# A change to a kernel

A Trainium2 kernel in Tile for eight cores. Each change is traced through the code before it is run; then its result is given, and at the end why.

## The reference

~~~python
import math
import jax, jax.numpy as jnp
from jax import lax
import numpy as np
D_MODEL = 2048
BATCH = 1
SEQ = 256
DEPTH = 2
HEAD_DIM = 128
N_ATTN_HEADS = D_MODEL // (2 * HEAD_DIM)
N_CONV_GROUPS = D_MODEL // (2 * HEAD_DIM)
D_ATTN = N_ATTN_HEADS * HEAD_DIM
D_CONV = N_CONV_GROUPS * HEAD_DIM
D_MIX = D_ATTN + D_CONV
D_IN = 3 * D_ATTN + 3 * D_CONV
SPLIT_POINTS = (D_ATTN, 2 * D_ATTN, 3 * D_ATTN, 3 * D_ATTN + D_CONV, 3 * D_ATTN + 2 * D_CONV)
D_FF = 4 * D_MODEL
CONV_WIDTH = 3
DILATED_CONFIGS = ((128, 1), (512, 4), (2048, 16))
BAND_BLOCK = 128
ROPE_THETA = 10000.0
DEEPNORM_ALPHA = (2 * DEPTH) ** 0.25
DEEPNORM_BETA = (8 * DEPTH) ** -0.25
MOD_SCALE = 0.1
LN_EPS = 1e-5
RMS_EPS = 1e-6
NEG_INF = -1e30
kernel_name = "hymba_dilated_attn_shortconv_deepnorm_adaln"
def _layer_norm(x, g, b):
    xf = x.astype(jnp.float32)
    mu = jnp.mean(xf, axis=-1, keepdims=True)
    var = jnp.mean(jnp.square(xf - mu), axis=-1, keepdims=True)
    y = (xf - mu) * lax.rsqrt(var + LN_EPS) * g.astype(jnp.float32) + b.astype(jnp.float32)
    return y.astype(x.dtype)
def _group_rms_norm(x, g):
    b, s, d = x.shape
    xf = x.astype(jnp.float32).reshape(b, s, d // HEAD_DIM, HEAD_DIM)
    xf = xf * lax.rsqrt(jnp.mean(jnp.square(xf), axis=-1, keepdims=True) + RMS_EPS)
    return (xf.reshape(b, s, d) * g.astype(jnp.float32)).astype(x.dtype)
def _rotary(t):
    s, dh = t.shape[2], t.shape[3]
    inv_freq = ROPE_THETA ** (-jnp.arange(0, dh, 2, dtype=jnp.float32) / dh)
    ang = jnp.arange(s, dtype=jnp.float32)[:, None] * inv_freq[None, :]
    cos = jnp.concatenate([jnp.cos(ang), jnp.cos(ang)], axis=-1)
    sin = jnp.concatenate([jnp.sin(ang), jnp.sin(ang)], axis=-1)
    tf = t.astype(jnp.float32)
    t1, t2 = jnp.split(tf, 2, axis=-1)
    rot = jnp.concatenate([-t2, t1], axis=-1)
    return (tf * cos + rot * sin).astype(t.dtype)
def _dilated_branch(q, k, v, window, dilation):
    b, h, s, dh = q.shape
    span = window // dilation
    seg = s // dilation
    nblk = -(-seg // BAND_BLOCK)
    pad = nblk * BAND_BLOCK - seg
    def to_blocks(t):
        t = t.reshape(b, h, seg, dilation, dh).transpose(0, 1, 3, 2, 4)
        t = jnp.pad(t, ((0, 0), (0, 0), (0, 0), (0, pad), (0, 0)))
        return t.reshape(b, h, dilation, nblk, BAND_BLOCK, dh)
    def with_prev(t):
        prev = jnp.pad(t[:, :, :, :-1], ((0, 0), (0, 0), (0, 0), (1, 0), (0, 0), (0, 0)))
        return jnp.concatenate([prev, t], axis=4)
    qb = to_blocks(q)
    kk = with_prev(to_blocks(k))
    vv = with_prev(to_blocks(v))
    scores = jnp.einsum('bhrnqd,bhrnkd->bhrnqk', qb, kk,
                        preferred_element_type=jnp.float32) * (dh ** -0.5)
    qi = jnp.arange(BAND_BLOCK)[:, None]
    kj = jnp.arange(2 * BAND_BLOCK)[None, :]
    dist = BAND_BLOCK + qi - kj
    band = (dist >= 0) & (dist <= span)
    has_prev = (jnp.arange(nblk)[:, None, None] > 0) | (kj[None] >= BAND_BLOCK)
    valid = band[None] & has_prev
    scores = jnp.where(valid, scores, NEG_INF)
    lse = jax.nn.logsumexp(scores, axis=-1)
    probs = jnp.exp(scores - lse[..., None])
    out = jnp.einsum('bhrnqk,bhrnkd->bhrnqd', probs, vv.astype(jnp.float32))
    out = out.reshape(b, h, dilation, nblk * BAND_BLOCK, dh)[:, :, :, :seg]
    out = out.transpose(0, 1, 3, 2, 4).reshape(b, h, s, dh)
    lse = lse.reshape(b, h, dilation, nblk * BAND_BLOCK)[..., :seg]
    lse = lse.transpose(0, 1, 3, 2).reshape(b, h, s)
    return out, lse
def _dilated_mixture(q, k, v):
    outs, lses = [], []
    for window, dilation in DILATED_CONFIGS:
        o, l = _dilated_branch(q, k, v, window, dilation)
        outs.append(o)
        lses.append(l)
    weights = jax.nn.softmax(jnp.stack(lses, axis=0), axis=0)
    return jnp.sum(weights[..., None] * jnp.stack(outs, axis=0), axis=0)
def _causal_short_conv(h, w):
    s = h.shape[1]
    hp = jnp.pad(h, ((0, 0), (CONV_WIDTH - 1, 0), (0, 0)))
    return sum(w[i] * hp[:, i:i + s] for i in range(CONV_WIDTH))
def setup_float32(seed: int = 0) -> dict:
    key = jax.random.key(0)
    ks = jax.random.split(key, 16)
    f32 = jnp.float32
    col_scale = jnp.ones((D_IN,), f32).at[2 * D_ATTN:3 * D_ATTN].set(DEEPNORM_BETA)
    return {
        "x": jax.random.normal(ks[0], (BATCH, SEQ, D_MODEL), f32),
        "c": jax.random.normal(ks[1], (BATCH, D_MODEL), f32),
        "w_in": jax.random.normal(ks[2], (DEPTH, D_MODEL, D_IN), f32) * (D_MODEL ** -0.5) * col_scale,
        "conv_w": jax.random.normal(ks[3], (DEPTH, CONV_WIDTH, D_CONV), f32) * (CONV_WIDTH ** -0.5),
        "mix_norm_g": 1.0 + 0.02 * jax.random.normal(ks[4], (DEPTH, D_MIX), f32),
        "w_out": jax.random.normal(ks[5], (DEPTH, D_MIX, D_MODEL), f32) * (D_MIX ** -0.5) * DEEPNORM_BETA,
        "w_mod": jax.random.normal(ks[6], (DEPTH, D_MODEL, 6 * D_MODEL), f32) * (D_MODEL ** -0.5) * MOD_SCALE,
        "b_mod": 0.01 * jax.random.normal(ks[7], (DEPTH, 6 * D_MODEL), f32),
        "ln1_g": 1.0 + 0.02 * jax.random.normal(ks[8], (DEPTH, D_MODEL), f32),
        "ln1_b": 0.01 * jax.random.normal(ks[9], (DEPTH, D_MODEL), f32),
        "w_ff1": jax.random.normal(ks[10], (DEPTH, D_MODEL, D_FF), f32) * (D_MODEL ** -0.5) * DEEPNORM_BETA,
        "w_ff2": jax.random.normal(ks[11], (DEPTH, D_FF, D_MODEL), f32) * (D_FF ** -0.5) * DEEPNORM_BETA,
        "ln2_g": 1.0 + 0.02 * jax.random.normal(ks[12], (DEPTH, D_MODEL), f32),
        "ln2_b": 0.01 * jax.random.normal(ks[13], (DEPTH, D_MODEL), f32),
    }
def reference_float32(x, c, w_in, conv_w, mix_norm_g, w_out, w_mod, b_mod,
              ln1_g, ln1_b, w_ff1, w_ff2, ln2_g, ln2_b):
    b, s, _ = x.shape
    cond = jax.nn.silu(c)
    def heads(t):
        return t.reshape(b, s, N_ATTN_HEADS, HEAD_DIM).transpose(0, 2, 1, 3)
    for l in range(DEPTH):
        mod = cond @ w_mod[l] + b_mod[l]
        sh1, sc1, g1, sh2, sc2, g2 = jnp.split(mod[:, None, :], 6, axis=-1)
        u = x * (1.0 + sc1) + sh1
        proj = u @ w_in[l]
        q, k, v, gate_b, gate_c, h_in = jnp.split(proj, SPLIT_POINTS, axis=-1)
        attn = _dilated_mixture(_rotary(heads(q)), _rotary(heads(k)), heads(v))
        attn = attn.transpose(0, 2, 1, 3).reshape(b, s, D_ATTN).astype(x.dtype)
        conv = gate_b * _causal_short_conv(gate_c * h_in, conv_w[l])
        mixed = _group_rms_norm(jnp.concatenate([attn, conv], axis=-1), mix_norm_g[l])
        x = _layer_norm(DEEPNORM_ALPHA * x + (1.0 + g1) * (mixed @ w_out[l]), ln1_g[l], ln1_b[l])
        u = x * (1.0 + sc2) + sh2
        ff = jnp.square(jax.nn.relu(u @ w_ff1[l])) @ w_ff2[l]
        x = _layer_norm(DEEPNORM_ALPHA * x + (1.0 + g2) * ff, ln2_g[l], ln2_b[l])
    return x
_drawn_inputs = setup_float32
def setup_float32(seed=0):
    import zlib
    import numpy as np
    out = dict(_drawn_inputs(seed))
    spreads = {}
    factors = {'mix_norm_g': 5.493, 'ln1_b': 3.199, 'ln2_b': 3.284}
    for name, (base, spread) in spreads.items():
        noise = np.random.default_rng([zlib.crc32(name.encode()), seed]).standard_normal(out[name].shape)
        drawn = base * np.exp(spread * noise) if base else spread * noise
        out[name] = __import__('jax').numpy.asarray(drawn.astype(out[name].dtype))
    for name, factor in factors.items():
        out[name] = (out[name] * factor).astype(out[name].dtype)
    return out
def setup_inputs():
    return {k: jnp.asarray(v).astype(jnp.bfloat16) for k, v in setup_float32(0).items()}
def reference(**inputs):
    out = reference_float32(**{k: v.astype(jnp.float32) for k, v in inputs.items()})
    return jax.tree.map(lambda v: v.astype(jnp.bfloat16), out)
~~~

## The kernel

This version passes the check below. Parts that the changes do not touch are left out, as marked.

~~~python
import math
import numpy as np
import concourse.bass as bass
from concourse import mybir
BF = mybir.dt.bfloat16
F32 = mybir.dt.float32
ALU = mybir.AluOpType
ACTF = mybir.ActivationFunctionType
ALL8 = ("core_a", "core_b", "hbm")
GROUPS = [list(range(8))]
D = 2048
S = 256
T = 128
L = 2
HD = 128
ALPHA = float((2 * L) ** 0.25)
LN_EPS = 1e-5
RMS_EPS = 1e-6
SCALE = HD ** -0.5
NEG = -1e30
NSLOT = 12
HOLDS = {"m00": 33, "m01": 37, "v00": 38, "r00": 78, "u00": 84, "r01": 89, "u01": 93, "m10": 108, "v10": 113, "m11": 117, "v11": 124}
MAXOUT = 4
PW = 2 * (T + 2) + 4
def input_shard_spec():
    return {
        "x": (None, None, ALL8),
        "w_in": (None, None, "core_a"),
        "mix_norm_g": (None, ALL8),
        "w_out": (None, None, ALL8),
        "ln1_g": (None, ALL8),
        "ln1_b": (None, ALL8),
        "w_ff1": (None, None, ALL8),
        "w_ff2": (None, ALL8, None),
    }
def _tables():
# ... lines 37 to 47 left out
    ident = np.eye(128)
    rot = np.zeros((128, 128))
    for j in range(64):
        rot[j + 64, j] = -1.0
        rot[j, j + 64] = 1.0
    bm_t = np.concatenate([ident, rot, cos, sin], axis=1)
    sel = np.zeros((8, 128, 4))
    for r in range(8):
        a = 1.0 if r < 4 else 0.0
        e = math.sqrt(RMS_EPS)
        sel[r] = [a, 1 - a, a * e, (1 - a) * e]
    return f.astype(np.float32), bm_t.astype(np.float32), sel.astype(np.float32)
def kernel(tc, ins, outs):
    import ml_dtypes
# ... lines 62 to 68 left out
    ET = mybir.EngineType
# ... lines 70 to 79 left out
    ):
        st1 = const.tile([20, 256], BF, name="st1")
        st2 = const.tile([16, 256], BF, name="st2")
        tb = const.tile([128, 768], BF, name="tb")
        xt = const.tile([128, 2, 256], BF, name="xt")
        selt = const.tile([128, 4], F32, name="selt")
        gb = const.tile([128, D], BF, name="gb")
        tf = const.tile([128, 384], F32, name="tf")
        nc.sync.dma_start(out=st1[0:8, :], in_=ins["c"][0, :].rearrange("(k c) -> k c", k=8))
        nc.scalar.dma_start(out=tb[:, 0:256], in_=b_dram[:, 0:256])
        bview = ins["b_mod"][:, :].flatten().rearrange("(v r c) -> v r c", v=12, r=8)
        nc.scalar.dma_start(out=st1[8:20, :].unsqueeze(1), in_=bview[:, bass.ds(pid, 1), :])
        nc.scalar.dma_start(out=xt[:], in_=ins["x"][0].rearrange("(h p) d -> p h d", p=128))
        nc.scalar.preload_act_table_set("natural_log_exp_and_others")
        for i, n in enumerate(("ln1_g", "ln1_b")):
# ... lines 95 to 100 left out
        nc.gpsimd.dma_start(out=selt[:], in_=sel_dram[bass.ds(pid * 128, 128), :])
        ident = tb[:, 0:128]
        rotm = tb[:, 128:256]
        cos = tb[:, 256:512]
        sin = tb[:, 512:768]
        bm = [tf[:, 0:128], tf[:, 128:384]]
        am, cm, esc, ebi = (selt[:, i : i + 1] for i in range(4))
        ones = const.tile([128, 128], BF, name="ones")
        nc.vector.memset(ones[:], 1.0)
        zz = const.tile([128, 512], BF, name="zz")
        nc.vector.memset(zz[:], 0.0)
        def warm(n):
            pw = pst.tile([128, 512], F32, name="st")
            for _ in range(n):
                nc.tensor.matmul(pw[:], ones[:], zz[:], start=True, stop=True)
        sgn = const.tile([128, 2], BF, name="sgn")
        nc.vector.memset(sgn[:, 0:1], -1.0 / D)
        nc.vector.memset(sgn[:, 1:2], 1.0 / D)
        epst = const.tile([128, 1], F32, name="epst")
        nc.vector.memset(epst[:], LN_EPS)
        nc.gpsimd.memset(gb[:], 0.0)
        rcp = [const.tile([128, 128], BF, name="rcp%d" % h) for h in range(2)]
        abp = [const.tile([128, 2, 128], BF, name="abp%d" % i) for i in range(3)]
        for a in (*rcp, *abp):
            nc.vector.memset(a[:], 0.0)
        identf = const.tile([128, 128], F32, name="identf")
        nc.vector.tensor_copy(identf[:], ident)
        prm1 = const.tile([128, 2, 20], F32, name="prm1")
        prm2 = const.tile([128, 2, 16], F32, name="prm2")
        def params(stage, prm, n):
            pt0 = pst.tile([128, 2, n], BF, name="st")
            for t in range(2):
                nc.tensor.transpose(pt0[:, t, :], stage[:, t * 128 : (t + 1) * 128], ident[0:n, 0:n])
            nc.vector.tensor_copy(prm[:], pt0[:])
        params(st1, prm1, 20)
        ex = const.tile([128, 2, 8], F32, name="ex")
# ... lines 137 to 139 left out
        cond = const.tile([128, 8, 2], BF, name="cond")
        nc.vector.tensor_tensor(
            cond[:].rearrange("p k t -> p t k"), ex[:], prm1[:, :, 0:8], op=ALU.mult
        )
        def lnp(i, l):
            return prm2[:, :, 2 * i + l]
        ubuf, vbuf, mbuf, rbuf = {}, {}, {}, {}
        for h in range(2):
            ubuf[h] = comm.tile([128, 8, PW], BF, name="uall%d" % h)
            mbuf[h] = comm.tile([128, 8, 2 * T], BF, name="mall%d" % h)
            rbuf[h] = comm.tile([128, 8, 2 * T], BF, name="rall%d" % h)
            vbuf[h] = comm.tile([128, 8, PW], BF, name="vall%d" % h)
        shared = [b[:] for b in (*ubuf.values(), *vbuf.values(), *mbuf.values(), *rbuf.values())]
        chain = []
        sync_dep = mybir.DependencyInfo(mybir.DependencyClass.Sync, mybir.DependencyReason.DATA)
        pace = [MAXOUT]
        def stream(dst, src, after=None):
            d = nc.sync.dma_start(out=dst, in_=src)
            if len(chain) >= pace[0]:
                tc.add_manual_dep(d.ins, chain[-pace[0]].ins.name, sync_dep, reason="pace")
            if after is not None:
                tc.add_manual_dep(d.ins, after.ins.name, sync_dep, reason="yield to an exchange")
            chain.append(d)
        plan = []
        count = [0, 0]
        class Weights:
            def __init__(self, src, k):
                self.src, self.k, self.v = src, k, None
                n = k // 4
                for a in range(4):
                    plan.append((self, a * n, (a + 1) * n))
                self.end = len(plan)
            def __getitem__(self, i):
                pump(self.end)
                return self.v[i]
        def extra(dst, src):
            plan.append((None, dst, src))
            count[1] += 1
        def pump(n, after=None):
            while count[0] < n:
                w, a, b = plan[count[0]]
                count[0] += 1
                if w is None:
                    stream(a, b)
                    continue
                if w.v is None:
                    t = wp.tile([128, 4096], BF, name="w")
                    w.v = t[:].rearrange("p (k c) -> p k c", k=w.k)
                stream(w.v[:, a:b], w.src[:, a:b], after)
                after = None
        def hold(key, op):
            if key in HOLDS:
                n = HOLDS[key] + count[1]
                assert count[0] <= n, (key, count[0], n)
                pump(n)
                pump(n + 1, op)
        def load_mod(l, v):
            src = ins["w_mod"][l].rearrange("(k p) (v c) -> p k v c", p=128, v=6)
            return Weights(src[:, :, v, bass.ds(pid * 256, 256)], 16)
        def load_in(l, s):
            src = ins["w_in"][l].rearrange("(k p) (s c) -> p k s c", p=128, s=3)
            return Weights(src[:, :, s, bass.ds((pid % 4) * 256, 256)], 16)
        def load_out(l):
            return Weights(ins["w_out"][l].rearrange("(k p) c -> p k c", p=128), 16)
        def load_ff1(l, j):
            src = ins["w_ff1"][l].rearrange("(k p) c -> p k c", p=128)
            return Weights(src[:, :, j * 256 : (j + 1) * 256], 16)
        def load_ff2(l, j):
            src = ins["w_ff2"][l].rearrange("(k p) c -> p k c", p=128)
            return Weights(src[:, :, j * 512 : (j + 1) * 512], 8)
        W = {}
# ... lines 211 to 230 left out
        modt = const.tile([128, L, 6, 2], F32, name="modt")
        def mod_vec(l, v, wv):
            pm = pst.tile([128, 2], F32, name="st")
            for t in range(2):
                for k in range(16):
                    nc.tensor.matmul(
                        pm[:, t : t + 1],
                        wv[:, k, t * 128 : (t + 1) * 128],
                        cond[:, k // 2, k % 2 : k % 2 + 1],
                        start=k == 0,
                        stop=k == 15,
                    )
            m = modt[:, l, v, :]
            b = prm1[:, :, 8 + l * 6 + v]
            if v in (1, 2, 4, 5):
                nc.vector.scalar_tensor_tensor(m, pm[:], 1.0, b, op0=ALU.add, op1=ALU.add)
            else:
                nc.vector.tensor_tensor(m, pm[:], b, op=ALU.add)
        fold = const.tile([128, L, 2, 4, 2], F32, name="fold")
        def fold_a(l, which, sc):
            g, b = lnp(2 * which, l), lnp(2 * which + 1, l)
            f = fold[:, l, which]
            nc.vector.tensor_tensor(f[:, 0, :], g, sc, op=ALU.mult)
            nc.vector.tensor_tensor(f[:, 1, :], b, sc, op=ALU.mult)
            nc.vector.tensor_scalar(f[:, 2, :], g, ALPHA, None, op0=ALU.mult)
            nc.vector.tensor_scalar(f[:, 3, :], b, ALPHA, None, op0=ALU.mult)
        def fold_b(l, which, sh):
            f = fold[:, l, which]
            nc.vector.tensor_tensor(f[:, 1, :], f[:, 1, :], sh, op=ALU.add)
        xres = [const.tile([128, 2, T], F32, name="xres%d" % h) for h in range(2)]
        kT = const.tile([128, 2, S], BF, name="kT")
        vT = const.tile([128, 2, 2, T], BF, name="vT")
        pc = const.tile([128, 2, 2 + S], BF, name="pc")
        nc.vector.memset(pc[:], 0.0)
        wd = const.tile([128, L, 3, 2, 128], BF, name="wd")
        hT = [const.tile([128, 8, T], BF, name="hT%d" % h) for h in range(2)]
        abr = const.tile([128, 4, 256], BF, name="abr")
        def conv_diag(l):
            for i in range(3):
                for g in range(2):
                    nc.scalar.activation(
                        wd[:, l, i, g], ident, ACTF.Identity,
                        scale=prm2[:, g, 10 + 3 * l + i : 11 + 3 * l + i],
                    )
        with tc.collective(replica_groups=GROUPS, shared_outs=shared, sems=20) as cc:
            sems = iter(cc.sems)
            def allgather(dst, src):
                r = next(sems)
                inc = cc.remote_dma_broadcast_einops(
                    dst[:].bitcast(F32), src[:].bitcast(F32), remote_sem=r, repeat="R p f -> S p R f"
                )
                cc.wait_inc(r, inc, acquire=[dst[:]])
            def alltoall(dst, src):
                r = next(sems)
                inc = cc.remote_dma_broadcast_einops(
                    dst[:], src[:], remote_sem=r, rearrange="R p S f -> S p R f"
                )
                cc.wait_inc(r, inc, acquire=[dst[:]])
            def moving(buf, k, n):
                o = (k % 2) * (T + 2)
                return buf[:, k // 2, o : o + n]
            def proj_mm(ps, w, buf, part, n, more):
                for k in range(8 * part, 8 * part + 8):
                    for g in range(2):
                        nc.tensor.matmul(
                            ps[:, g, 0:n],
                            w[:, k, g * 128 : (g + 1) * 128],
                            moving(buf, k, n),
                            start=k == 0 and g == 0,
                            stop=k == 15 and g == 1 and not more,
                        )
            def ab_copy(ps, s):
                nc.vector.tensor_copy(abp[s % 3][:, :, 0:2], ps[:, :, T : T + 2])
            def ab_rows(s):
                pt = pst.tile([128, 2, 128], BF, name="st")
                for g in range(2):
                    nc.tensor.transpose(pt[:, g, :], abp[s % 3][:, g, :], ident)
                nc.scalar.activation(
                    abr[:, s, :], pt[:].rearrange("p g c -> p (g c)"), ACTF.Identity
                )
            def rank2(ps, s, rows):
                for g in range(2):
                    nc.tensor.matmul(
                        ps[:, g, 0:T],
                        abr[:, s, g * 128 : (g + 1) * 128],
                        rows[:],
                        start=False,
                        stop=g == 1,
                    )
            def rank2_apart(ps, s, rows):
                pc2 = patt.tile([128, 2, T], F32, name="att")
                for g in range(2):
                    nc.tensor.matmul(
                        pc2[:, g], abr[:, s, g * 128 : (g + 1) * 128], rows[:], start=True, stop=True
                    )
                cr = work.tile([128, 2, T], F32, name="cr")
                nc.scalar.activation(cr[:], pc2[:], ACTF.Identity)
                t1 = work.tile([128, 2, T], F32, name="t1")
                nc.vector.tensor_tensor(t1[:], ps[:, :, 0:T], cr[:], op=ALU.add)
                return t1
            def ln_send(ps, gate, f, h, dst, extra=True):
                z = half.tile([128, 2, T], F32, name="z%d" % h)
                zb = half.tile([128, 2, T], BF, name="zb%d" % h)
                zq = half.tile([128, 2, T], BF, name="zq%d" % h)
                for t in range(2):
                    nc.vector.scalar_tensor_tensor(
                        z[:, t, :], ps[:, t, :], gate[:, t : t + 1], xres[h][:, t, :],
                        op0=ALU.mult, op1=ALU.add,
                    )
                    nc.scalar.activation(zq[:, t], z[:, t], ACTF.Square)
                nc.vector.tensor_copy(zb[:], z[:])
                return [None, z, zb, zq, f, extra]
            def ln_scale(st, h):
                _, z, _, _, f, extra = st
                us = half.tile([128, PW], BF, name="us%d" % h)
                uv = us[:, 0 : 2 * T + 4].rearrange("p (t c) -> p t c", t=2)
                for t in range(2):
                    nc.vector.tensor_scalar(
                        uv[:, t, 0:T], z[:, t, :], f[:, 0, t : t + 1], None, op0=ALU.mult
                    )
                if extra:
                    nc.vector.tensor_copy(uv[:, :, T:], f[:, 0:2, :].rearrange("p i t -> p t i"))
                else:
                    nc.vector.memset(uv[:, :, T:], 0.0)
                st[0] = us
            def ln_stats(st, dst, key):
                us, z, zb, zq, _, _ = st
                pz = pst.tile([128, 2], F32, name="st")
                for i, a in enumerate((zb, zq)):
                    for t in range(2):
                        nc.tensor.matmul(
                            pz[:, i : i + 1], a[:, t, :], sgn[:, i : i + 1], start=t == 0, stop=t == 1
                        )
                op = nc.vector.tensor_copy(us[:, 2 * T + 4 :].bitcast(F32), pz[:])
                hold(key, op)
                allgather(dst, us)
                return z
            def ln_recv(dst, key):
                cols = half.tile([128, 4], F32, name="cols" + key)
                s2 = cols[:, 2:4]
                nc.vector.tensor_reduce(
                    out=s2,
                    in_=dst[:, :, 2 * T + 4 :].bitcast(F32).rearrange("p r i -> p i r"),
                    axis=mybir.AxisListType.X,
                    op=ALU.add,
                )
                var = work.tile([128, 2], F32, name="var")
                nc.vector.scalar_tensor_tensor(
                    var[:, 0:1], s2[:, 0:1], s2[:, 0:1], s2[:, 1:2], op0=ALU.mult, op1=ALU.subtract
                )
                nc.vector.tensor_scalar(var[:, 0:1], var[:, 0:1], -1.0, 0.0, op0=ALU.mult, op1=ALU.max)
                rc = rcp[int(key[1])]
                nc.vector.tensor_copy(rc[:, 0:1], s2[:, 0:1])
                nc.scalar.activation(var[:, 1:2], var[:, 0:1], ACTF.Ln, bias=epst[:])
                nc.scalar.activation(rc[:, 1:2], var[:, 1:2], ACTF.Exp, scale=0.5)
                nc.scalar.activation(cols[:, 0:1], var[:, 1:2], ACTF.Exp, scale=-0.5)
                return rc, cols
            def ln_rows(rc, key):
                pt = pst.tile([128, T], BF, name="st")
                nc.tensor.transpose(pt[:], rc[:], ident)
                rows = half.tile([128, T], BF, name="rows" + key)
                nc.scalar.activation(rows[:], pt[:], ACTF.Identity)
                return rows
            def ln_bcast(cols, key):
                pb = pst.tile([128, 2, T], F32, name="st")
                for i in range(2):
                    nc.tensor.transpose(
                        pb[:, i, :], cols[:, 2 * i : 2 * i + 1].broadcast_to([128, 128]), identf[:]
                    )
                bc = half.tile([128, 2, T], F32, name="bc" + key)
                nc.scalar.activation(bc[:], pb[:], ACTF.Identity)
                return bc
            def new_xres(z, bc, f, h):
                rb = bc[:, 0].unsqueeze(1).broadcast_to([128, 2, T])
                nb = bc[:, 1].unsqueeze(1).broadcast_to([128, 2, T])
                nc.gpsimd.tensor_tensor(z[:], z[:], nb, op=ALU.add)
                nc.gpsimd.tensor_tensor(z[:], z[:], rb, op=ALU.mult)
                for t in range(2):
                    nc.gpsimd.tensor_scalar(
                        xres[h][:, t, :], z[:, t, :], f[:, 2, t : t + 1], f[:, 3, t : t + 1],
                        op0=ALU.mult, op1=ALU.add,
                    )
            def attention(l, h, xb):
                cs = cos[:, h * T : (h + 1) * T].unsqueeze(1).broadcast_to([128, 2, T])
                sn = sin[:, h * T : (h + 1) * T].unsqueeze(1).broadcast_to([128, 2, T])
                qr = half.tile([128, 2, T], BF, name="qr%d" % h)
                nb = h + 1
                nk = nb * T
                for s, dst in ((0, qr[:]), (1, kT[:, :, h * T : (h + 1) * T])):
                    t1 = work.tile([128, 2, T], BF, name="t1b")
                    nc.vector.tensor_tensor(t1[:], xb[:, s], cs, op=ALU.mult)
                    t2 = work.tile([128, 2, T], BF, name="t2b")
                    nc.vector.tensor_tensor(t2[:], xb[:, s], sn, op=ALU.mult)
                    yield
                    pr = patt.tile([128, 2, T], F32, name="att")
# ... lines 426 to 430 left out
                for g in range(2):
                    pss = patt.tile([128, nk], F32, name="att")
                    nc.tensor.matmul(pss[:], qr[:, g, :], kT[:, g, 0:nk], start=True, stop=True)
                    sm = work.tile([128, 256], F32, name="sm")
                    mx = work.tile([128, 2], F32, name="mx")
# ... lines 436 to 440 left out
                    p = work.tile([128, 256], BF, name="p")
# ... lines 442 to 446 left out
                pt = half.tile([128, 2, 2, T], BF, name="pt%d" % h)
                ppt = patt.tile([128, 2, nb, T], BF, name="att")
# ... lines 449 to 452 left out
                pv = patt.tile([128, 2, T], BF, name="att")
# ... lines 454 to 459 left out
                pcv = patt.tile([128, 2, T], F32, name="att")
# ... lines 461 to 466 left out
                cv = half.tile([128, 2, T], F32, name="cv%d" % h)
# ... lines 468 to 471 left out
                po = patt.tile([128, 2, T], F32, name="att")
                pl = patt.tile([128, 2, T], F32, name="att")
                osel = half.tile([128, 2, T], F32, name="osel%d" % h)
                sq = half.tile([128, 2, T], BF, name="sq%d" % h)
                l2 = half.tile([128, 2, T], BF, name="l2%d" % h)
# ... lines 477 to 489 left out
                rr = half.tile([128, 2, T], F32, name="rr%d" % h)
                ms = half.tile([128, 2 * T], BF, name="ms%d" % h)
                pms = patt.tile([128, 2, T], F32, name="att")
# ... lines 493 to 509 left out
            for h in range(2):
                p = patt.tile([128, 2, T], BF, name="att")
# ... lines 512 to 516 left out
            for h in range(2):
                us = half.tile([128, PW], BF, name="us%d" % h)
# ... lines 519 to 538 left out
            for l in range(L):
# ... lines 540 to 543 left out
                xb = [half.tile([128, 3, 2, T], BF, name="xb%d" % h) for h in range(2)]
# ... lines 545 to 547 left out
                def sec_mm(h, s, g):
                    if g == 0:
                        pss[h, s] = pacc.tile([128, 2, T + 2], F32, name="acc")
                    proj_mm(pss[h, s], ws[s], ubuf[h], g, T + 2 if l > 0 and h == 0 else T, l > 0 and h == 1)
                def sec_out(h, s):
                    ps = pss[h, s]
                    if l == 0:
                        nc.scalar.activation(xb[h][:, s], ps[:, :, 0:T], ACTF.Identity)
                    else:
                        rb = bcs[h][:, 0].unsqueeze(1).broadcast_to([128, 2, T])
                        if h == 0:
                            src = rank2_apart(ps, s, pend[h][0])
                        else:
                            rank2(ps, s, pend[h][0])
                            src = ps[:, :, 0:T]
                        nc.vector.tensor_tensor(xb[h][:, s], src[:], rb, op=ALU.mult)
                def sec(h, s):
                    sec_mm(h, s, 0)
                    sec_mm(h, s, 1)
                    sec_out(h, s)
                def A():
                    next(att[0])
                def B():
                    next(att[1])
                def recv(h):
                    pend[h] = ln_recv(ubuf[h], "u%d" % h)
                def rows(h):
                    pend[h] = (ln_rows(pend[h][0], "u%d" % h), pend[h][1])
                    bcs[h] = ln_bcast(pend[h][1], "u%d" % h)
                def recv(h):
                    pend[h] = ln_recv(ubuf[h], "u%d" % h)
                def rows(h):
                    pend[h] = (ln_rows(pend[h][0], "u%d" % h), pend[h][1])
                    bcs[h] = ln_bcast(pend[h][1], "u%d" % h)
                def M(v):
                    mod_vec(l, v, wm[v])
                def out_mm(h, ps, t):
                    for k in range(16):
                        nc.tensor.matmul(
                            ps[:, t, :],
                            wo[:, k, t * 128 : (t + 1) * 128],
                            mbuf[h][:, k // 2, (k % 2) * T : (k % 2 + 1) * T],
                            start=k == 0,
                            stop=k == 15,
                        )
# ... lines 593 to 691 left out
                po = pacc.tile([128, 2, T], F32, name="acc")
# ... lines 693 to 712 left out
                def out_b1():
                    po = pacc.tile([128, 2, T], F32, name="acc")
                    out_mm(1, po, 0)
                    out_mm(1, po, 1)
                    st = ln_send(po, modt[:, l, 2], f1, 1, vbuf[1])
                    ln_scale(st, 1)
                    return st
                def out_b2(st):
                    zf[1] = ln_stats(st, vbuf[1], "v%d1" % l)
                if l == 0:
                    nc.gpsimd.dma_start(out=gb[0:1, :], in_=ins["ln2_g"][L - 1 : L, :])
                    nc.gpsimd.dma_start(out=gb[1:2, :], in_=ins["ln2_b"][L - 1 : L, :])
                pf = {}
                rws, bcf = {}, {}
                def f_mm(h, j, g):
                    if g == 0:
                        pf[h, j] = pacc.tile([128, 2, T + 2], F32, name="acc")
                    proj_mm(pf[h, j], w1[j], vbuf[h], g, T + 2 if h == 0 else T, h == 1)
                def f_out(h, j):
                    ps = pf[h, j]
                    if h == 0:
                        src = rank2_apart(ps, j, rws[h][0])
                    else:
                        rank2(ps, j, rws[h][0])
                        src = ps[:, :, 0:T]
                    r = work.tile([128, 2, T], F32, name="r")
                    rb = bcf[h][:, 0].unsqueeze(1).broadcast_to([128, 2, T])
                    nc.vector.scalar_tensor_tensor(
                        r[:], src[:], 0.0, rb, op0=ALU.max, op1=ALU.mult
                    )
                    nc.scalar.activation(hT[h][:, 2 * j : 2 * j + 2, :], r[:], ACTF.Square)
                def f_recv(h):
                    rws[h] = ln_recv(vbuf[h], "v%d" % h)
                def f_rows(h):
                    rws[h] = (ln_rows(rws[h][0], "v%d" % h), rws[h][1])
                    bcf[h] = ln_bcast(rws[h][1], "v%d" % h)
# ... lines 749 to 753 left out
                if l == 0:
                    order = [(h, j) for j in range(4) for h in range(2)]
                else:
                    order = [(h, j) for h in range(2) for j in range(4)]
                b_at = order.index((1, 0))
                for i, (h, j) in enumerate(order):
                    f_mm(h, j, 0)
                    if i == (2 if l else 0):
                        out_b2(stb)
                    if i == b_at and l == 0:
                        f_recv(1)
                    if i > 0:
# ... lines 766 to 777 left out
                    if i > 0:
                        f_out(*order[i - 1])
                    if l > 0 and i == 1:
                        stb = out_b1()
                f_out(*order[-1])
                new_xres(zf[0], bcf[0], f1, 0)
                new_xres(zf[1], bcf[1], f1, 1)
                if not last:
                    conv_diag(l + 1)
                fs = [half.tile([128, 8, 2 * T], BF, name="fs%d" % h) for h in range(2)]
                def g_mm(h, j):
                    ps = pacc.tile([128, 4, T], F32, name="acc")
                    for k in range(8):
                        for i in range(4):
                            nc.tensor.matmul(
                                ps[:, i, :],
                                w2[j][:, k, i * 128 : (i + 1) * 128],
                                hT[h][:, k, :],
                                start=k == 0 and i == 0,
                                stop=k == 7 and i == 3,
                            )
                    op = nc.scalar.activation(
                        fs[h][:, 2 * j : 2 * j + 2, :].rearrange("p s f -> p (s f)"),
                        ps[:].rearrange("p i f -> p (i f)"),
                        ACTF.Identity,
                    )
                    if j == 3:
                        hold("r%d%d" % (l, h), op)
                f2 = fold[:, l, 1]
                def reduce_send(h, l=l, f2=f2):
                    ps = pacc.tile([128, 2, T], F32, name="acc")
                    for r in range(8):
                        nc.tensor.matmul(
                            ps[:].rearrange("p t f -> p (t f)"), ident, rbuf[h][:, r, :],
                            start=r == 0, stop=r == 7,
                        )
                    return ln_send(ps, modt[:, l, 5], f2, h, ubuf[h], extra=l < L - 1)
                if last:
                    mod_vec(l, 5, wm5)
                    nc.vector.tensor_copy(f2[:, 0, :], lnp(2, l))
                def a_send(h):
                    st = reduce_send(h)
                    ln_scale(st, h)
                    return st
                def finish_mm(h):
                    pys = []
                    for c in range(4):
                        py = (pacc if c % 2 else patt).tile(
                            [128, 512], F32, name="acc" if c % 2 else "att"
                        )
                        for j in range(4):
                            nc.tensor.matmul(
                                py[:, j * 128 : (j + 1) * 128], moving(ubuf[h], 4 * c + j, T), ident,
                                start=j == 0, stop=False,
                            )
                        pys.append(py)
                    return pys
                def finish(h):
                    rc, cols = ln_recv(ubuf[h], "u%d" % h)
                    yt = half.tile([128, 8, 2 * T], BF, name="fs%d" % h)
                    yt = yt[:].rearrange("p r f -> p (r f)")
                    pys = finish_mm(h)
                    rows = ln_rows(rc, "u%d" % h)
                    for c in range(4):
                        py = pys[c]
                        nc.tensor.matmul(
                            py[:], rows[:], gb[:, c * 512 : (c + 1) * 512], start=False, stop=True
                        )
                        ysl = yt[:, c * 512 : (c + 1) * 512]
                        if c % 2:
                            nc.vector.tensor_scalar(ysl, py[:], cols[:, 0:1], None, op0=ALU.mult)
                            eng = nc.sync
                        else:
                            nc.scalar.activation(ysl, py[:], ACTF.Identity, scale=cols[:, 0:1])
                            eng = nc.scalar
                        eng.dma_start(
                            out=out[0, h * T : (h + 1) * T, c * 512 : (c + 1) * 512], in_=ysl
                        )
                if last:
                    for j in range(4):
                        g_mm(0, j)
                    alltoall(rbuf[0], fs[0])
                    g_mm(1, 0)
                    g_mm(1, 1)
                    st = a_send(0)
                    g_mm(1, 2)
                    ln_stats(st, ubuf[0], "u10")
                    g_mm(1, 3)
                    alltoall(rbuf[1], fs[1])
                    finish(0)
                    st = a_send(1)
                    ln_stats(st, ubuf[1], "u11")
                    warm(8)
                    finish(1)
                else:
                    for j in range(4):
                        g_mm(0, j)
                    alltoall(rbuf[0], fs[0])
                    mod_vec(l, 5, wm5)
                    mod_vec(l + 1, 1, wm1)
                    fold_a(l, 1, modt[:, l + 1, 1])
# ... lines 879 to 889 left out
~~~

## The check

Each version is built for the chip and then run in the instruction-level simulator with its race detector on. The run must end, and the outputs must be finite and agree with the reference within bounds. A version can fail by a data race, a semaphore race, a deadlock, NaN or inf, wrong values, a read of memory that it has not written, or a refusal by the build. The simulator fills memory that was never written with NaN and refuses most reads of bytes that still belong to an earlier tile. Tile gives a tile its slot at its first write; tiles of one tag take their slots in the order in which the code first writes them, while other ready work may be reordered; a deadlock over slots is found when the kernel is built. The race detector takes semaphore waits and drains, with what follows from them, as order. Queue order serves between TensorE's matmuls and transposes, except in the row-tile case below; on another engine it does not order a compute instruction's write after an earlier compute instruction's read, whatever the distance. It also counts as data races, when nothing orders them, two engines on one PSUM bank and 32-partition quadrant, reads included; two matmuls from different row tiles of one tiling mode into one bank and quadrant; and two Pool instructions in which different Q7 cores both read or both write the same 16 partitions, the cores being counted from each operand's start partition. A wait on an engine's compute instruction covers its earlier compute instructions. Most reads of SBUF or PSUM bytes last written under another tensor's name are refused, padding included.

## Change 1, to the kernel above

~~~diff
--- before.py
+++ after.py
@@ -19,7 +19,7 @@
 SCALE = HD ** -0.5
 NEG = -1e30
 NSLOT = 12
-HOLDS = {"m00": 33, "m01": 37, "v00": 38, "r00": 78, "u00": 84, "r01": 89, "u01": 93, "m10": 108, "v10": 113, "m11": 117, "v11": 124}
+HOLDS = {"m00": 33, "m01": 37, "v00": 38, "r00": 78, "u00": 84, "r01": 89, "u01": 93, "m10": 108, "v10": 113, "m11": 117, "v11": 124, "x1": 136}
 MAXOUT = 4
 PW = 2 * (T + 2) + 4
 def input_shard_spec():
@@ -51,6 +51,9 @@
         rot[j + 64, j] = -1.0
         rot[j, j + 64] = 1.0
     bm_t = np.concatenate([ident, rot, cos, sin], axis=1)
+    tok = np.arange(128) // 8
+    bs = (tok[:, None] == tok[None, :]) / D
+    f = np.concatenate([f, bs], axis=1)
     sel = np.zeros((8, 128, 4))
     for r in range(8):
         a = 1.0 if r < 4 else 0.0
@@ -83,8 +86,8 @@
         tb = const.tile([128, 768], BF, name="tb")
         xt = const.tile([128, 2, 256], BF, name="xt")
         selt = const.tile([128, 4], F32, name="selt")
-        gb = const.tile([128, D], BF, name="gb")
-        tf = const.tile([128, 384], F32, name="tf")
+        gb = const.tile([128, 2, 256], BF, name="gb")
+        tf = const.tile([128, 512], F32, name="tf")
         nc.sync.dma_start(out=st1[0:8, :], in_=ins["c"][0, :].rearrange("(k c) -> k c", k=8))
         nc.scalar.dma_start(out=tb[:, 0:256], in_=b_dram[:, 0:256])
         bview = ins["b_mod"][:, :].flatten().rearrange("(v r c) -> v r c", v=12, r=8)
@@ -104,6 +107,7 @@
         cos = tb[:, 256:512]
         sin = tb[:, 512:768]
         bm = [tf[:, 0:128], tf[:, 128:384]]
+        bsum = tf[:, 384:512]
         am, cm, esc, ebi = (selt[:, i : i + 1] for i in range(4))
         ones = const.tile([128, 128], BF, name="ones")
         nc.vector.memset(ones[:], 1.0)
@@ -118,7 +122,6 @@
         nc.vector.memset(sgn[:, 1:2], 1.0 / D)
         epst = const.tile([128, 1], F32, name="epst")
         nc.vector.memset(epst[:], LN_EPS)
-        nc.gpsimd.memset(gb[:], 0.0)
         rcp = [const.tile([128, 128], BF, name="rcp%d" % h) for h in range(2)]
         abp = [const.tile([128, 2, 128], BF, name="abp%d" % i) for i in range(3)]
         for a in (*rcp, *abp):
@@ -149,7 +152,8 @@
             mbuf[h] = comm.tile([128, 8, 2 * T], BF, name="mall%d" % h)
             rbuf[h] = comm.tile([128, 8, 2 * T], BF, name="rall%d" % h)
             vbuf[h] = comm.tile([128, 8, PW], BF, name="vall%d" % h)
-        shared = [b[:] for b in (*ubuf.values(), *vbuf.values(), *mbuf.values(), *rbuf.values())]
+        xall = comm.tile([128, 8, 68], BF, name="xall")
+        shared = [xall[:]] + [b[:] for b in (*ubuf.values(), *vbuf.values(), *mbuf.values(), *rbuf.values())]
         chain = []
         sync_dep = mybir.DependencyInfo(mybir.DependencyClass.Sync, mybir.DependencyReason.DATA)
         pace = [MAXOUT]
@@ -720,8 +724,10 @@
                 def out_b2(st):
                     zf[1] = ln_stats(st, vbuf[1], "v%d1" % l)
                 if l == 0:
-                    nc.gpsimd.dma_start(out=gb[0:1, :], in_=ins["ln2_g"][L - 1 : L, :])
-                    nc.gpsimd.dma_start(out=gb[1:2, :], in_=ins["ln2_b"][L - 1 : L, :])
+                    for i, n in enumerate(("ln2_g", "ln2_b")):
+                        src = ins[n][L - 1, :].rearrange("(c f) -> c f", c=8)
+                        for t in range(16):
+                            nc.gpsimd.dma_start(out=gb[8 * t : 8 * t + 8, i, :], in_=src)
                 pf = {}
                 rws, bcf = {}, {}
                 def f_mm(h, j, g):
@@ -756,7 +762,22 @@
                 else:
                     order = [(h, j) for h in range(2) for j in range(4)]
                 b_at = order.index((1, 0))
+                def x_send():
+                    xs = half.tile([128, 8, 68], BF, name="xs")
+                    for hh in range(2):
+                        nc.vector.tensor_copy(
+                            xs[:, :, hh * 32 : hh * 32 + 32].rearrange("p r (j t) -> p j r t", j=2),
+                            xres[hh][:].rearrange("p j (r t) -> p j r t", r=8),
+                        )
+                    op = nc.vector.tensor_copy(
+                        xs[:, :, 64:68].bitcast(F32),
+                        modt[:, l, 5, :].unsqueeze(1).broadcast_to([128, 8, 2]),
+                    )
+                    hold("x1", op)
+                    alltoall(xall, xs)
                 for i, (h, j) in enumerate(order):
+                    if last and i == 6:
+                        mod_vec(l, 5, wm5)
                     f_mm(h, j, 0)
                     if i == (2 if l else 0):
                         out_b2(stb)
@@ -779,10 +800,16 @@
                         f_out(*order[i - 1])
                     if l > 0 and i == 1:
                         stb = out_b1()
+                    if last and i == 3:
+                        new_xres(zf[0], bcf[0], f1, 0)
+                    if last and i == 5:
+                        new_xres(zf[1], bcf[1], f1, 1)
+                    if last and i == 6:
+                        x_send()
                 f_out(*order[-1])
-                new_xres(zf[0], bcf[0], f1, 0)
-                new_xres(zf[1], bcf[1], f1, 1)
                 if not last:
+                    new_xres(zf[0], bcf[0], f1, 0)
+                    new_xres(zf[1], bcf[1], f1, 1)
                     conv_diag(l + 1)
                 fs = [half.tile([128, 8, 2 * T], BF, name="fs%d" % h) for h in range(2)]
                 def g_mm(h, j):
@@ -812,63 +839,112 @@
                             start=r == 0, stop=r == 7,
                         )
                     return ln_send(ps, modt[:, l, 5], f2, h, ubuf[h], extra=l < L - 1)
-                if last:
-                    mod_vec(l, 5, wm5)
-                    nc.vector.tensor_copy(f2[:, 0, :], lnp(2, l))
                 def a_send(h):
                     st = reduce_send(h)
                     ln_scale(st, h)
                     return st
-                def finish_mm(h):
-                    pys = []
-                    for c in range(4):
-                        py = (pacc if c % 2 else patt).tile(
-                            [128, 512], F32, name="acc" if c % 2 else "att"
+                def gated(h, c, src):
+                    o = fs[h][:].rearrange("p r (j t c) -> p r j t c", j=2, t=16)[:, :, c % 2, :, c // 2]
+                    i = src.rearrange("p (r t) -> p r t", r=8)
+                    g = gate[:, 2 * (c // 2) + c % 2 : 2 * (c // 2) + c % 2 + 1]
+                    if c % 2:
+                        nc.vector.tensor_scalar(o, i, g, None, op0=ALU.mult)
+                    else:
+                        nc.scalar.activation(o, i, ACTF.Identity, scale=g)
+                def gl_mm(h, j):
+                    if j < 3:
+                        ps = pacc.tile([128, 4, T], F32, name="acc")
+                        for k in range(8):
+                            for i in range(4):
+                                nc.tensor.matmul(
+                                    ps[:, i, :], w2[j][:, k, i * 128 : (i + 1) * 128], hT[h][:, k, :],
+                                    start=k == 0 and i == 0, stop=k == 7 and i == 3,
+                                )
+                        for i in range(4):
+                            gated(h, 4 * j + i, ps[:, i, :])
+                        return
+                    for m in range(2):
+                        ps = patt.tile([128, 2, T], F32, name="att")
+                        for k in range(8):
+                            for i in range(2):
+                                nc.tensor.matmul(
+                                    ps[:, i, :],
+                                    w2[j][:, k, (2 * m + i) * 128 : (2 * m + i + 1) * 128],
+                                    hT[h][:, k, :],
+                                    start=k == 0 and i == 0, stop=k == 7 and i == 1,
+                                )
+                        for i in range(2):
+                            gated(h, 4 * j + 2 * m + i, ps[:, i, :])
+                def t_reduce(h):
+                    ps = pacc.tile([128, 256], F32, name="acc")
+                    for j in range(2):
+                        o = ps[:, j * 128 : (j + 1) * 128]
+                        nc.tensor.matmul(o, xr[:, 2 * h + j, :], ident, start=j == 0, stop=False)
+                    for j in range(2):
+                        o = ps[:, j * 128 : (j + 1) * 128]
+                        for r in range(8):
+                            nc.tensor.matmul(
+                                o, rbuf[h][:, r, j * 128 : (j + 1) * 128], ident,
+                                start=False, stop=j == 1 and r == 7,
+                            )
+                    sums = half.tile([128, 2], F32, name="sums%d" % h)
+                    sq = work.tile([128, 256], F32, name="sm")
+                    nc.vector.tensor_reduce(
+                        out=sums[:, 0:1], in_=ps[:], axis=mybir.AxisListType.X, op=ALU.add
+                    )
+                    nc.scalar.activation(sq[:], ps[:], ACTF.Square, accum_out=sums[:, 1:2])
+                    return ps, sums
+                def t_send(h, st):
+                    ps, sums = st
+                    pz = pst.tile([128, 2], F32, name="st")
+                    nc.tensor.matmul(pz[:], bsum, sums[:], start=True, stop=True)
+                    mv = half.tile([128, 2], F32, name="mv%d" % h)
+                    nc.vector.tensor_copy(mv[:], pz[:])
+                    var = work.tile([128, 2], F32, name="var")
+                    nc.vector.scalar_tensor_tensor(
+                        var[:, 0:1], mv[:, 0:1], mv[:, 0:1], mv[:, 1:2], op0=ALU.mult, op1=ALU.subtract
+                    )
+                    nc.vector.tensor_scalar(var[:, 0:1], var[:, 0:1], -1.0, 0.0, op0=ALU.mult, op1=ALU.max)
+                    nc.scalar.activation(var[:, 1:2], var[:, 0:1], ACTF.Ln, bias=epst[:])
+                    nc.scalar.activation(var[:, 1:2], var[:, 1:2], ACTF.Exp, scale=-0.5)
+                    t = work.tile([128, 256], F32, name="sm")
+                    nc.vector.scalar_tensor_tensor(
+                        t[:], ps[:], mv[:, 0:1], gb[:, 0], op0=ALU.subtract, op1=ALU.mult
+                    )
+                    y = half.tile([128, 256], BF, name="ms%d" % h)
+                    nc.vector.scalar_tensor_tensor(
+                        y[:], t[:], var[:, 1:2], gb[:, 1], op0=ALU.mult, op1=ALU.add
+                    )
+                    allgather(mbuf[h], y)
+                def store(h):
+                    dst = out[0, h * T : (h + 1) * T, :].rearrange("(r t) (c f) -> (t c) r f", r=8, c=8)
+                    for i, eng in enumerate((nc.sync, nc.scalar)):
+                        eng.dma_start(out=dst[:, 4 * i : 4 * i + 4], in_=mbuf[h][:, 4 * i : 4 * i + 4])
+                if last:
+                    gt = half.tile([128, 8, 2], F32, name="gate")
+                    nc.gpsimd.tensor_copy(gt[:], xall[:, :, 64:68].bitcast(F32))
+                    gate = gt[:].rearrange("p c j -> p (c j)")
+                    xr = half.tile([128, 4, 128], BF, name="xr")
+                    for q in range(4):
+                        nc.gpsimd.tensor_copy(
+                            xr[:, q].rearrange("p (t c) -> p t c", c=8),
+                            xall[:, :, q * 16 : q * 16 + 16].rearrange("p c t -> p t c"),
                         )
-                        for j in range(4):
-                            nc.tensor.matmul(
-                                py[:, j * 128 : (j + 1) * 128], moving(ubuf[h], 4 * c + j, T), ident,
-                                start=j == 0, stop=False,
-                            )
-                        pys.append(py)
-                    return pys
-                def finish(h):
-                    rc, cols = ln_recv(ubuf[h], "u%d" % h)
-                    yt = half.tile([128, 8, 2 * T], BF, name="fs%d" % h)
-                    yt = yt[:].rearrange("p r f -> p (r f)")
-                    pys = finish_mm(h)
-                    rows = ln_rows(rc, "u%d" % h)
-                    for c in range(4):
-                        py = pys[c]
-                        nc.tensor.matmul(
-                            py[:], rows[:], gb[:, c * 512 : (c + 1) * 512], start=False, stop=True
-                        )
-                        ysl = yt[:, c * 512 : (c + 1) * 512]
-                        if c % 2:
-                            nc.vector.tensor_scalar(ysl, py[:], cols[:, 0:1], None, op0=ALU.mult)
-                            eng = nc.sync
-                        else:
-                            nc.scalar.activation(ysl, py[:], ACTF.Identity, scale=cols[:, 0:1])
-                            eng = nc.scalar
-                        eng.dma_start(
-                            out=out[0, h * T : (h + 1) * T, c * 512 : (c + 1) * 512], in_=ysl
-                        )
-                if last:
                     for j in range(4):
-                        g_mm(0, j)
+                        gl_mm(0, j)
                     alltoall(rbuf[0], fs[0])
-                    g_mm(1, 0)
-                    g_mm(1, 1)
-                    st = a_send(0)
-                    g_mm(1, 2)
-                    ln_stats(st, ubuf[0], "u10")
-                    g_mm(1, 3)
+                    gl_mm(1, 0)
+                    st = t_reduce(0)
+                    gl_mm(1, 1)
+                    t_send(0, st)
+                    gl_mm(1, 2)
+                    gl_mm(1, 3)
                     alltoall(rbuf[1], fs[1])
-                    finish(0)
-                    st = a_send(1)
-                    ln_stats(st, ubuf[1], "u11")
-                    warm(8)
-                    finish(1)
+                    store(0)
+                    warm(6)
+                    st = t_reduce(1)
+                    t_send(1, st)
+                    store(1)
                 else:
                     for j in range(4):
                         g_mm(0, j)
~~~

### Trace

1. Hunks in order.
- HOLDS gains `"x1": 136`.
- `_tables` appends a 128-column block `bs` to `f`.
- `gb` becomes [128, 2, 256] BF and `tf` becomes [128, 512] F32; the view `bsum = tf[:, 384:512]` is new.
- The `gb` memset goes.
- `xall` [128, 8, 68] BF joins `comm` and `shared`.
- 32 Pool DMAs fill `gb`.
- `x_send` is added. `mod_vec(l, 5, wm5)` and both `new_xres` calls move into the loop for the last layer.
- The last-layer tail is replaced by `gated`, `gl_mm`, `t_reduce`, `t_send` and `store`. These touch tags acc, att, st, sm, var and ms, plus new half tags.

2. `bsum`. `tok = arange(128) // 8`, so `bs[k, m]` is 1/2048 when k and m share a group of eight. `bm` ends at column 384, and `bsum` takes 384:512. The `tf` load and the first lines of `_tables` are left out. If `f` had 384 columns and the load covers `tf[:]`, the bytes are written; the printed slices agree with that.

3. `gb`. Trip t=0 writes partitions 0–7, t=7 writes 56–63, t=15 writes 120–127, each for i=0 and i=1 and 256 columns. So all 128 × 512 elements are written, and the lost memset leaves no hole. Partition 8t+c holds features 256c to 256c+255. `ln2_g` is absent from `input_shard_spec`, so 2048 values split into c=8.

4. `x_send` layout. The output view is [128, 2, 8, 16] with steps 16, 68, 1; the input is `xres[hh]` as [128, 2, 8, 16]. For r=0, hh=0, j=0 elements 0..15 are filled; for hh=1, j=1, 48..63. Elements 64:68 start at byte 128 of a 136-byte row, so the F32 view is aligned, and it takes `modt[:, l, 5, :]` broadcast to [128, 8, 2]. All 68 elements are written before `alltoall(xall, xs)`.

5. Are the inputs of `x_send` ready? For the last layer `order` is (0,0)..(0,3),(1,0)..(1,3). `new_xres(..., 0)` at i=3 needs `bcf[0]`, which `f_out(0,0)` already used at i=1. `new_xres(..., 1)` at i=5 needs `zf[1]`, set by `out_b2` at i=2, and `bcf[1]`, used just before by `f_out(1,0)`. `mod_vec` precedes `f_mm` at i=6. `out_b1` at i=1 read `xres[1]` before its overwrite. Every name is bound in time. `wm5` has no definition between the loop and its old use, so it is bound at or before the loop, in lines left out.

6. Does `hold("x1", op)` trip `assert count[0] <= n`? The weights are 12 mod, 6 in, 2 out, 8 ff1 and 8 ff2, which is 36, at four chunks each: 144 plus extras. The hold pumps to 137 plus extras, so `plan` is not overrun. Before it, `mod_vec` pumps `wm5.end`. If `wm5` precedes the last ff2 weights, the end is at most 128 and the assert holds; if it were planned after all of ff2, the end would be 144 and the assert would fail. The order stands in lines left out. `v11: 124` is 20 short of the end, which fits either. The old last layer consumed `wm5` before `g_mm`, which favours the first. This stays a residual risk.

7. Slots of `wp`. Chunk 136 opens weight 34, which with `NSLOT` 12 (if that is the pool depth) needs a slot freed by an earlier weight, such as weight 22. That is an early layer-1 weight, read long before i=6. The DMA waits for `op`, a Vector copy that needs only earlier chunks. No cycle.

8. Semaphores. Exchanges before: two initial u (region left out), then per layer m, r, v, u twice each: 2 + 16 = 18. After: the two last u gathers become two `mbuf` gathers, and `xall` adds one: 19 of `sems=20`. Each call takes its own semaphore, so no wait can be met by another's increments.

9. `mbuf[h]` is reused as a remote destination. Can a peer write it while `out_mm` still reads? A peer sends `y` only after its `t_reduce(h)` received `rbuf[h]` from every core. Each core's `fs[h]` needs `hT[h]`, hence `vbuf[h]`, hence its own `out_mm(h)`. The chain orders the write after the read. `xall` has a single use.

10. Unpacking. On core r, `xall[p, c, 16q+t]` is feature 256c+128j+p at token 128h+16r+t, with q=2h+j. `xr[:, q]` regroups this as (t c). `gt[p, c, j]` flattens to index 2c+j, and `gated` picks `2 * (c // 2) + c % 2`, which is block c of 16. Blocks 0, 7, 15 map to (core 0, j 0), (3, 1), (7, 1). The Pool copies all start at partition 0, so each Q7 core keeps its own 16 partitions, and all operands are in SBUF.

11. `gated` writes `fs[h][:, r, j, t, c]`: 8 × 16 elements per block. The sixteen blocks cover 2·16·8 = 256 per r, so nothing unwritten is sent. Scalar and Vector alternate on one PSUM tile; is that a bank race? The Trainium skill treats even two reads in one bank and quadrant as a collision. Tile serialises two engines on one bank within a tensor, and that closes it. The same holds for the reduce and the Square in `t_reduce`.

12. Written-bits in `t_reduce`. The first loop has `start=j == 0`: j=0 clears the bank and writes columns 0–127; j=1 has start False, finds clear bits and overwrites 128–255. The sixteen `rbuf` matmuls then add. A start on j=1 would have erased j=0's bits; it is not set. `gl_mm` for j=3 starts only at k=0, i=0, and i=1 meets cleared bits likewise. The Trainium skill states this idiom for disjoint columns.

13. Arithmetic. Each `rbuf` slice as stationary with `ident` gives out[(t c), f], so partition 8t+c has columns j·128+f, matching `gb`. The xr residual already carries ALPHA through `f[:, 2]` and `f[:, 3]`. Gating the partials before the sum is linear, and v=5 includes the 1. `bsum` gives mean and mean square per token; `mean² − E`, negated, clamped, then Ln and Exp give the reciprocal deviation. Rounding the residual to bf16 costs about 2^-9 relative, the output's own scale.

14. PSUM slots at the tail. acc order: gl_mm(1,0), t_reduce(0) held, gl_mm(1,1), then `t_send` releases. Two acc slots are enough; the loop already keeps `pf` of trip i−1 beside trip i. att and st take one tile after another, each freed after its last access.

15. `store`. `"(r t) (c f) -> (t c) r f"`: t steps 2048 and c steps 256 with eight entries, so (t c) is one step of 256 over 128. Two DMAs cover r 0–3 and 4–7. Both read `mbuf[h]` after `wait_inc(..., acquire=[dst[:]])`.

16. Space: `gb` loses 3072 bytes; `tf` gains 512, `xall` 1088, `xs` 1088, `xr` 1024, the rest little. The net is small unless the half pool is deep, and the total cannot be formed.

17. Weighing. No printed line yields a fault. The riskiest new access is the peers' write into `mbuf[h]`, closed by `t_reduce` reading `rbuf[h]` first. The chief doubts are the hold of 136 against the unseen plan order, and the unseen `tf` load. The forecast is a pass.

Verdict before the run: it passes the check (chance of passing: 77 in 100).

### Result

The version produced NaN or inf.

~~~text
concourse.bass_interp.WorkerFailure: Worker process crashed during simulation: 2 (exit code 1), 7 (exit code 1), 8 (exit code 1)
Worker 2 raised bass_rust.NonfiniteError: xs_2960 has 1 nan elements, 0.011488970588235293%
(The other workers' errors are in this exception's `raised`, and on stderr.)
~~~

## Trying a fix

The message reports one NaN in `xs`, at 0.011488970588235293%. That is one in 8704 = 128 × 68, one receiver's slice. `x_send` stores two F32 gates per slice through `xs[:, :, 64:68].bitcast(F32)`, but `alltoall(xall, xs)` sends `src[:]` as BF. Each gate is therefore checked as two bf16 values. Its lower half is arbitrary mantissa bits, and about one pattern in 256 has an all-ones exponent with a nonzero mantissa, which reads as NaN. With 256 gates per core such a pattern is expected about once, so the gate itself need not be NaN. The gate copy in the change set this off. A repair must send those words as F32, as `allgather` does. Doing it in `alltoall` keeps the gates' precision; the bf16 pairs in `xs` and `fs` stay finite, since the upper element supplies the exponent.

~~~diff
--- before.py
+++ after.py
@@ -288,5 +288,5 @@
                 r = next(sems)
                 inc = cc.remote_dma_broadcast_einops(
-                    dst[:], src[:], remote_sem=r, rearrange="R p S f -> S p R f"
+                    dst[:].bitcast(F32), src[:].bitcast(F32), remote_sem=r, rearrange="R p S f -> S p R f"
                 )
                 cc.wait_inc(r, inc, acquire=[dst[:]])
~~~

The send now checks each gate as one finite F32, and each bf16 pair takes its exponent from a finite element. Rows of 68 and 256 elements become 34 and 128 whole words, with the same bytes, order and counts. The new risk is the F32 view in the rearranging send, which so far has been used only by `allgather`. Values or races in the new tail, which the NaN hid, could still fail; the traced layouts and ordering weigh for a pass. Chance of passing: 85 in 100.

The patched version passed the check.

The run confirms that the F32 view in `alltoall` ends the stop and that the new tail agrees with the reference; it was not run on a chip. The patch only quiets the check: the same bytes move, and nothing is given up. "A repair must send those words as F32" is too strong: a bf16 gate would also keep such patterns out of the send, at a loss of precision (not run). `allgather` sends its F32 view with `repeat=`, `alltoall` now with `rearrange=`.

## Why change 1 failed

The deciding rule is that an operand sent as `alltoall` and `allgather` send it here, with `rearrange=` or `repeat=`, is checked for finite values in the dtype under which the send names it. It is read from the message and from the patch, which changes only that dtype. Before the change `allgather` protected its F32 statistics with `bitcast(F32)`, and the printed sources of `alltoall` held only BF data.

On a chip the copy, with source and destination both BF, would carry these bytes unchanged, and only the checker objects (not run).

The trace in hindsight. Step 4 fell short, though what it says is true. It quoted the F32 view of `xs[:, :, 64:68]`, checked its alignment and that "All 68 elements are written before `alltoall(xall, xs)`", and stopped there. It left out the dtype in which a mixed buffer is sent.

The printed code gives the hint. `allgather`, whose `us` also ends in F32 words, sends `src[:].bitcast(F32)`, while `alltoall` sends plain `src[:]`. Comparing the two helpers for a buffer of mixed dtypes, then reading the low half of an F32 word as BF, would have shown the risk.

Step 10 met the same words again in `xall` and passed over the transport. Step 17's "No printed line yields a fault" was therefore false: the line `alltoall(xall, xs)` does. Step 6's doubt about the hold is answered by the run: simulation began, so the build's assert did not trip. Step 2's doubt about the `tf` load is answered by the patched version, which passed with that load unchanged.

To carry over. When a change packs F32 words into a BF buffer that a remote send carries, check the dtype under which the send names the whole buffer. The low half of a finite F32 word can read as a BF NaN, while pairs of finite BF values read as finite F32.
